# A change to a kernel

A Trainium2 kernel in Tile for eight cores. Each change is traced through the code before it is run; then its result is given, and at the end why.

## The inputs

From the reference program:

~~~python
D_MODEL = 2048
BATCH = 1
SEQ = 512
DEPTH = 1
GRID_W = 64
PLE_DIM = 256
HG_HEADS = 8
HG_DK = 128
HG_DV = 128
HG_W = HG_HEADS * HG_DK
HG_CHUNK = 64
NA_HEADS = 8
NA_HD = 128
NA_W = NA_HEADS * NA_HD
NA_KH = 8
NA_KW = 16
N_IN = 5 * HG_W + 4 * NA_W + 2 * D_MODEL
EPS = 1e-6
NEG = -1e30
F_MIN = 1e-6
kernel_name = "hybrid_hgrn2_natten_gated_encoder"
_SPLITS = [HG_W, 2 * HG_W, 3 * HG_W, 4 * HG_W, 5 * HG_W,
           5 * HG_W + NA_W, 5 * HG_W + 2 * NA_W, 5 * HG_W + 3 * NA_W,
           5 * HG_W + 4 * NA_W, 5 * HG_W + 4 * NA_W + D_MODEL]
_drawn_inputs = setup_float32
def setup_float32(seed: int = 0) -> dict:
    key = jax.random.key(0)
    ks = jax.random.split(key, 16)
    n = jax.random.normal
    f32 = jnp.float32
    return {
        "x": n(ks[0], (BATCH, SEQ, D_MODEL), f32),
        "p": n(ks[1], (DEPTH, BATCH, SEQ, PLE_DIM), f32),
        "norm_g": 1.0 + 0.02 * n(ks[2], (DEPTH, D_MODEL), f32),
        "w_in": n(ks[3], (DEPTH, D_MODEL, N_IN), f32) * D_MODEL ** -0.5,
        "hgrn_lb": n(ks[4], (DEPTH, 2, HG_W), f32),
        "hgrn_onorm": 1.0 + 0.02 * n(ks[5], (DEPTH, HG_DV), f32),
        "na_qnorm": 1.0 + 0.02 * n(ks[6], (DEPTH, NA_HD), f32),
        "na_knorm": 1.0 + 0.02 * n(ks[7], (DEPTH, NA_HD), f32),
        "na_rpb": 0.02 * n(ks[8], (DEPTH, NA_HEADS, 2 * NA_KH - 1, 2 * NA_KW - 1), f32),
        "w_branch_a": n(ks[9], (DEPTH, HG_W, D_MODEL), f32) * HG_W ** -0.5,
        "w_branch_b": n(ks[10], (DEPTH, NA_W, D_MODEL), f32) * NA_W ** -0.5,
        "w_out": n(ks[11], (DEPTH, D_MODEL, D_MODEL), f32) * D_MODEL ** -0.5,
        "ple_norm": 1.0 + 0.02 * n(ks[12], (DEPTH, D_MODEL), f32),
        "w_ple_gate": n(ks[13], (DEPTH, D_MODEL, D_MODEL), f32) * D_MODEL ** -0.5,
        "w_ple": n(ks[14], (DEPTH, PLE_DIM, D_MODEL), f32) * PLE_DIM ** -0.5,
    }
def setup_float32(seed=0):
    import zlib
    import numpy as np
    out = dict(_drawn_inputs(seed))
    spreads = {}
    factors = {'norm_g': 6.518,
     'hgrn_onorm': 24.705,
     'na_qnorm': 8.0,
     'na_knorm': 8.0,
     'na_rpb': 100.382,
     'ple_norm': 200.0,
     'w_ple_gate': 31.584,
     'p': 6.245,
     'w_ple': 6.248}
    for name, (base, spread) in spreads.items():
        noise = np.random.default_rng([zlib.crc32(name.encode()), seed]).standard_normal(out[name].shape)
        drawn = base * np.exp(spread * noise) if base else spread * noise
        out[name] = __import__('jax').numpy.asarray(drawn.astype(out[name].dtype))
    for name, factor in factors.items():
        out[name] = (out[name] * factor).astype(out[name].dtype)
    return out
def setup_inputs():
    return {k: jnp.asarray(v).astype(jnp.bfloat16) for k, v in setup_float32(0).items()}
~~~

## The kernel

This version passes the check below.

~~~python
import heapq
import itertools
import numpy as np
import ml_dtypes
import concourse.bass as bass
from concourse import mybir
BF = mybir.dt.bfloat16
FH = mybir.dt.float16
F32 = mybir.dt.float32
U8 = mybir.dt.uint8
AF = mybir.ActivationFunctionType
ALU = mybir.AluOpType
AX = mybir.AxisListType
ET = mybir.EngineType
ORDERED = {ET.PE, ET.Activation, ET.Pool, ET.SP, ET.DVE}
EPS = 1e-6
FMIN = 1e-6
NEG = -1e30
ALL8 = ("core_a", "core_b", "hbm")
PSCALE = 64.0
SSCALE = 2.0 ** -16
PERM = [8 * (15 - p % 16) + 7 - p // 16 for p in range(128)]
def input_shard_spec():
    return {
        "na_rpb": (None, ALL8, None, None),
        "w_branch_a": (None, None, ALL8),
        "w_branch_b": (None, None, ALL8),
        "w_out": (None, None, ALL8),
        "ple_norm": (None, ALL8),
        "w_ple_gate": (None, None, ALL8),
        "w_ple": (None, None, ALL8),
    }
def view(t, off, dims):
    a = t[:]
    return bass.AP(tensor=a.tensor, offset=a.offset + off, ap=[list(a.ap[0])] + [list(d) for d in dims])
def tables():
    s = np.arange(128)
    lv = np.zeros((128, 7, 128), np.uint8)
    for i in range(7):
        m = 1 << i
        lv[:, i, :] = ((s[:, None] // (2 * m)) == (s[None, :] // (2 * m))) & ((s[:, None] // m) != (s[None, :] // m))
    cm = np.zeros((128, 3, 32, 8), np.float32)
    for n, b in enumerate((0, 1, 3)):
        for q in range(128):
            c = 16 * b + q // 8
            c0 = min(max(c - 8, 0), 48)
            for j in range(32):
                cc = 16 * b - 8 + j
                if not (c0 <= cc < c0 + 16):
                    cm[q, n, j, :] = NEG
    return lv, cm[PERM].reshape(128, 768).astype(ml_dtypes.bfloat16)
def kernel(tc, ins, outs):
    nc = tc.nc
    out = outs[0]
    lvn, cmn = tables()
    lv_d = nc.inline_tensor(lvn.reshape(128, 896), name="lvmask")
    cm_d = nc.inline_tensor(cmn, name="colmask")
    idb_d = nc.inline_tensor(np.eye(128).astype(ml_dtypes.bfloat16), name="idbf")
    rev_d = nc.inline_tensor(np.eye(128)[PERM].astype(ml_dtypes.bfloat16), name="revbf")
    idh_d = nc.inline_tensor(np.eye(128).astype(np.float16), name="idfh")
    w_in = ins["w_in"]
    with (
        tc.sbuf_pool(name="c", bufs=1) as cp,
        tc.sbuf_pool(name="wp", bufs=4) as wp,
        tc.sbuf_pool(name="wk", bufs=2) as wk,
        tc.psum_pool(name="mm", bufs=3) as pmm,
        tc.psum_pool(name="lv", bufs=2) as plv,
        tc.psum_pool(name="ax", bufs=3) as pax,
        tc.tile_pool(name="dr", bufs=1, space=bass.MemoryType.DRAM) as dr,
    ):
        early = tc.sbuf_pool(name="early", bufs=1)
        ep = early.__enter__()
        with tc.manual_schedule(engines=ORDERED):
            nc.scalar.preload_act_table_set("sigmoid_and_others")
            nhalf = cp.tile([128, 4], F32, name="nhalf")
            nc.gpsimd.memset(nhalf[:], -0.5)
            rp = cp.tile([1, 512], BF, name="rp")
            nc.gpsimd.memset(rp[:], 0.0)
            idb = cp.tile([128, 128], BF, name="idb")
            idh = cp.tile([128, 128], FH, name="idh")
            prm = cp.tile([18, 128], BF, name="prm")
            prn = cp.tile([3, 128], BF, name="prn")
            xb = [ep.tile([128, 2048], BF, name=f"xb{b}") for b in range(4)]
            def load_x(b):
                nc.sync.dma_start(out=xb[b][:], in_=ins["x"][0, b * 128:(b + 1) * 128, :])
            zz = ep.tile([128, 128], FH, name="zz")
            nc.vector.memset(zz[:], 0.0)
            load_x(0)
            nc.sync.dma_start(out=idh[:], in_=idh_d[:])
            for b in range(1, 4):
                load_x(b)
            nc.scalar.dma_start(out=prm[0:16, :], in_=ins["norm_g"][0].rearrange("(k p) -> k p", p=128))
            nc.scalar.dma_start(out=prm[16:18, :], in_=ins["ple_norm"][0].rearrange("(k p) -> k p", p=128))
            nc.gpsimd.dma_start(out=prn[0:1, :], in_=ins["hgrn_onorm"][0:1, :])
            nc.gpsimd.dma_start(out=prn[1:2, :], in_=ins["na_qnorm"][0:1, :])
            nc.gpsimd.dma_start(out=prn[2:3, :], in_=ins["na_knorm"][0:1, :])
            nc.gpsimd.dma_start(out=rp[0:1, 16:481], in_=ins["na_rpb"][0].rearrange("h a b -> h (a b)"))
            pid = nc.sync.partition_id()
            def wcol(base, width=128):
                return w_in[0, :, bass.ds(pid * width + base, width)].rearrange("(k p) c -> p k c", p=128)
            wt = {}
            def load_w(nm, base):
                wt[nm] = wp.tile([128, 16, 128], BF, name="w_" + nm, tag="w")
                nc.sync.dma_start(out=wt[nm][:], in_=wcol(base))
            load_w("hf", 2048)
            load_w("hb", 3072)
            rpd = dr.tile([1, 512], BF, name="rpd")
            nc.sync.dma_start(out=rpd[:], in_=rp[:])
            lvm = cp.tile([128, 7, 128], U8, name="lvm")
            cmk = cp.tile([128, 3, 32, 8], BF, name="cmk")
            rev = cp.tile([128, 128], BF, name="rev")
            nc.sync.dma_start(out=lvm[:].rearrange("p a b -> p (a b)"), in_=lv_d[:])
            load_w("hq", 0)
            braw = cp.tile([128, 8, 32], BF, name="braw")
            ra = rpd[:]
            for r_ in range(8):
                nc.sync.dma_start(
                    out=braw[r_ * 16:(r_ + 1) * 16, :, :],
                    in_=bass.AP(tensor=ra.tensor, offset=ra.offset + 8 + 31 * r_, ap=[[1, 16], [31, 8], [1, 32]]))
            nc.sync.dma_start(out=cmk[:].rearrange("p a b c -> p (a b c)"), in_=cm_d[:])
            nc.sync.dma_start(out=rev[:], in_=rev_d[:])
            load_w("nq", 5120)
            load_w("nk", 6144)
            wv = wp.tile([128, 16, 256], BF, name="wv", tag="wm", bufs=3)
            nc.sync.dma_start(out=wv[:, :, 0:128], in_=wcol(1024))
            nc.sync.dma_start(out=wv[:, :, 128:256], in_=wcol(7168))
            ones = cp.tile([128, 128], BF, name="ones")
            nc.gpsimd.memset(ones[:], 1.0)
            epsb = cp.tile([128, 1], F32, name="epsb")
            nc.gpsimd.memset(epsb[:], EPS)
            qn = cp.tile([128, 512], FH, name="qn")
            kn = cp.tile([128, 640], FH, name="kn")
            nc.gpsimd.memset(kn[:, 0:64], 0.0)
            nc.gpsimd.memset(kn[:, 576:640], 0.0)
            vsh = cp.tile([128, 5, 128], FH, name="vsh")
            nc.gpsimd.memset(vsh[0:64, 0, :], 0.0)
            nc.gpsimd.memset(vsh[64:128, 4, :], 0.0)
            prt = cp.tile([128, 21], F32, name="prt")
            pg = cp.tile([128, 3], F32, name="pg")
            ss = cp.tile([128, 4], F32, name="ss")
            rs = cp.tile([128, 4], F32, name="rs")
            xs = [ep.tile([128, 2048], FH, name=f"xs{b}") for b in range(4)]
            sh = cp.tile([128, 4, 2], F32, name="sh")
            hT = [cp.tile([128, 512], FH, name=f"hT{k}") for k in range(16)]
            pp = pax.tile([128, 21], BF, name="pp", tag="ax")
            tps = [None] * 8
            RK = float(np.sqrt(2048.0))
            for k2 in range(8):
                pool, tag = ((pmm, "mm"), (plv, "lv"), (pax, "ax"))[(2, 2, 1, 1, 0, 0, 0, 2)[k2]]
                tps[k2] = pool.tile([128, 2, 512], FH, name="tp", tag=tag)
            def stats(b):
                c = 1120 if b == 3 else 1408
                nc.scalar.activation(xs[b][:, 0:c], xb[b][:, 0:c], AF.Square, accum_out=sh[:, b, 0:1])
                nc.vector.scalar_tensor_tensor(
                    out=xs[b][:, c:2048], in0=xb[b][:, c:2048], scalar=1.0, in1=xb[b][:, c:2048],
                    op0=ALU.mult, op1=ALU.mult, accum_out=sh[:, b, 1:2])
                nc.vector.scalar_tensor_tensor(out=ss[:, b:b + 1], in0=sh[:, b, 0:1], scalar=2048 * EPS, in1=sh[:, b, 1:2],
                                               op0=ALU.add, op1=ALU.add)
                nc.gpsimd.tensor_tensor(out=rs[:, b:b + 1], in0=ss[:, b:b + 1], in1=nhalf[:, 0:1], op=ALU.pow)
            def scale_t(b):
                for u in range(2):
                    us = slice(u * 1024, (u + 1) * 1024)
                    nc.vector.tensor_scalar(out=xs[b][:, us], in0=xb[b][:, us], scalar1=rs[:, b:b + 1], scalar2=RK,
                                            op0=ALU.mult, op1=ALU.mult)
                for k in range(16):
                    nc.tensor.transpose(tps[k // 2][:, k % 2, b * 128:(b + 1) * 128], xs[b][:, k * 128:(k + 1) * 128], idh[:])
            for _ in range(54):
                nc.tensor.transpose(tps[6][:, 1, 384:512], zz[:], zz[:])
            stats(0)
            nc.vector.tensor_copy(idb[:], idh[:])
            nc.tensor.transpose(pp[:, 0:18], prm[:], idb[0:18, 0:18])
            nc.vector.tensor_copy(prt[:, 0:18], pp[:, 0:18])
            stats(1)
            scale_t(0)
            stats(2)
            scale_t(1)
            stats(3)
            scale_t(2)
            scale_t(3)
            for k in range(16):
                if k // 2 in (0, 2, 3, 5, 6):
                    nc.vector.tensor_scalar(out=hT[k][:], in0=tps[k // 2][:, k % 2, :], scalar1=prt[:, k:k + 1], scalar2=None, op0=ALU.mult)
                else:
                    nc.scalar.activation(hT[k][:], tps[k // 2][:, k % 2, :], AF.Copy, scale=prt[:, k:k + 1])
            nc.vector.tensor_scalar(out=pg[:, 0:2], in0=prt[:, 16:18], scalar1=1.0 / PSCALE, scalar2=None, op0=ALU.mult)
        early.__exit__(None, None, None)
        late = tc.sbuf_pool(name="late", bufs=1, reuse_waits="tile")
        lp = late.__enter__()
        OA = cp.tile([128, 8, 512], FH, name="OA")
        OB = cp.tile([128, 8, 512], FH, name="OB")
        YH = [[cp.tile([128, 8, 256], FH, name=f"YH{h}{j}") for j in range(2)] for h in range(2)]
        XH = [[cp.tile([128, 8, 256], FH, name=f"XH{h}{j}") for j in range(2)] for h in range(2)]
        SQ = [cp.tile([128, 8, 4], FH, name=f"SQ{h}") for h in range(2)]
        OU = [lp.tile([128, 8, 256], BF, name=f"OU{b}") for b in range(4)]
        bufs = [OA, OB] + YH[0] + YH[1] + XH[0] + XH[1] + SQ + OU
        with (
            tc.collective(replica_groups=[list(range(8))], shared_outs=[t[:] for t in bufs], sems=len(bufs)) as cc,
            tc.manual_schedule(engines=ORDERED),
        ):
            def gather(i, mine):
                inc = cc.remote_dma_broadcast_einops(bufs[i][:], mine[:], remote_sem=cc.sems[i], repeat="R p f -> S p R f")
                cc.wait_inc(cc.sems[i], inc, acquire=[bufs[i][:]])
            clock = [0.0]
            pending = []
            serial = itertools.count()
            def at(delay, fn):
                heapq.heappush(pending, (clock[0] + delay, next(serial), fn))
            def tick(ns):
                clock[0] += ns
                while pending and pending[0][0] <= clock[0]:
                    heapq.heappop(pending)[2]()
            def drain():
                while pending:
                    t, _, fn = heapq.heappop(pending)
                    clock[0] = max(clock[0], t)
                    fn()
            def col_mm(w, c0=0):
                ps = pmm.tile([128, 512], F32, name="ps", tag="mm")
                for k in range(16):
                    nc.tensor.matmul(ps[:], w[:, k, c0:c0 + 128], hT[k][:], start=k == 0, stop=k == 15)
                    tick(263)
                return ps
            Ft = cp.tile([128, 2, 512], F32, name="Ft")
            Kt = cp.tile([128, 2, 512], FH, name="Kt")
            Qt = cp.tile([128, 2, 512], FH, name="Qt")
            for d, nm in enumerate(("hf", "hb")):
                ps = col_mm(wt[nm])
                nc.scalar.activation(Ft[:, d, :], ps[:], AF.Sigmoid)
                nc.scalar.activation(Kt[:, d, :], ps[:], AF.Sigmoid, scale=-1.0)
                nc.vector.tensor_scalar(out=Ft[:, d, :], in0=Ft[:, d, :], scalar1=FMIN, scalar2=None, op0=ALU.max)
                if d == 1:
                    load_w("hg", 4096)
            kd = cp.tile([128, 512], FH, name="kd")
            Fm = {1: Ft}
            for i in range(1, 8):
                m = 1 << i
                n = 512 // m
                Fm[m] = cp.tile([128, 2, n], F32, name=f"F{m}")
                src = Fm[m // 2]
                nc.gpsimd.tensor_tensor(
                    out=Fm[m][:], in0=view(src, 0, [[2 * n, 2], [2, n]]), in1=view(src, 1, [[2 * n, 2], [2, n]]), op=ALU.mult)
                if i == 1:
                    nc.gpsimd.tensor_tensor(out=kd[:], in0=Kt[:, 0, :], in1=Kt[:, 1, :], op=ALU.add)
            bias = [cp.tile([128, 32, 8], BF, name=f"bias{i}") for i in range(3)]
            pp = pax.tile([128, 3], BF, name="pp", tag="ax")
            nc.tensor.transpose(pp[:], prn[:], idb[0:3, 0:3])
            nc.vector.tensor_copy(prt[:, 18:21], pp[:])
            nc.vector.tensor_scalar(out=pg[:, 2:3], in0=prt[:, 19:20], scalar1=128.0 ** -0.5, scalar2=None, op0=ALU.mult)
            ps = col_mm(wt["hq"])
            load_w("ng", 8192)
            sq_ = cp.tile([128, 512], F32, name="sq_")
            nc.scalar.activation(sq_[:], ps[:], AF.Sigmoid)
            nc.scalar.preload_act_table_set("natural_log_exp_and_others")
            q0 = cp.tile([128, 512], FH, name="q0")
            nc.vector.tensor_tensor(out=q0[:], in0=ps[:], in1=sq_[:], op=ALU.mult)
            nc.vector.tensor_tensor(out=Qt[:, 1, :], in0=q0[:], in1=Ft[:, 0, :], op=ALU.mult)
            nc.vector.tensor_tensor(out=Qt[:, 0, :], in0=q0[:], in1=Ft[:, 1, :], op=ALU.mult)
            A = cp.tile([128, 4, 512], FH, name="A")
            def dblk():
                return view(A, 0, [[640, 4], [1, 128]])
            def diagonal():
                pd = plv.tile([128, 4, 128], F32, name="pd", tag="lv")
                for j in range(4):
                    sl = slice(j * 128, (j + 1) * 128)
                    nc.tensor.matmul(pd[:, j, :], kd[:, sl], q0[:, sl], start=True, stop=True)
                nc.vector.tensor_tensor(out=dblk(), in0=pd[:], in1=view(idh, 0, [[0, 4], [1, 128]]), op=ALU.mult)
                tick(300)
            def level(i):
                m = 1 << i
                nm_ = 512 // m
                if m <= 64:
                    pd = plv.tile([128, 4, 128], F32, name="pd", tag="lv")
                    for j in range(4):
                        for d in range(2):
                            o = m * (1 - d)
                            dims = [[2 * m, 64 // m], [1, m]]
                            nc.tensor.matmul(view(pd, 128 * j + o, dims), Kt[:, d, j * 128:(j + 1) * 128],
                                             view(Qt, 512 * (1 - d) + 128 * j + o, dims), start=True, stop=True)
                elif m == 128:
                    pd = plv.tile([128, 4, 128], F32, name="pd", tag="lv")
                    for n_, (s_, t_) in enumerate(((0, 1), (1, 0), (2, 3), (3, 2))):
                        d = 0 if s_ < t_ else 1
                        nc.tensor.matmul(pd[:, n_, :], Kt[:, d, s_ * 128:(s_ + 1) * 128],
                                         Qt[:, 1 - d, t_ * 128:(t_ + 1) * 128], start=True, stop=True)
                else:
                    for d in range(2):
                        pd = plv.tile([128, 2, 256], F32, name="pd2", tag="lv")
                        for s2 in range(2):
                            s_ = 2 * d + s2
                            t0 = 256 * (1 - d)
                            nc.tensor.matmul(pd[:, s2, :], Kt[:, d, s_ * 128:(s_ + 1) * 128],
                                             Qt[:, 1 - d, t0:t0 + 256], start=True, stop=True)
                        nc.scalar.copy(A[:, 2 * d:2 * d + 2, 256 * (1 - d):256 * (1 - d) + 256], pd[:])
                if m < 256:
                    F = Fm[m]
                    dq = [[2 * m, nm_ // 2], [1, m]]
                    db = [[2, nm_ // 2], [0, m]]
                    kf = view(Kt, 0, dq)
                    kb = view(Kt, 512 + m, dq)
                    qv = view(Qt, 0, [[512 + m, 2]] + dq)
                    nc.gpsimd.tensor_tensor(out=kf, in0=kf, in1=view(F, 1, db), op=ALU.mult)
                    nc.vector.tensor_tensor(out=qv, in0=qv, in1=view(F, nm_ + 1, [[-(nm_ + 1), 2]] + db), op=ALU.mult)
                    nc.vector.tensor_tensor(out=kb, in0=kb, in1=view(F, nm_, db), op=ALU.mult)
                if m <= 64:
                    nc.vector.copy_predicated(dblk(), view(lvm, 128 * i, [[0, 4], [1, 128]]), pd[:])
                elif m == 128:
                    nc.scalar.copy(view(A, 128, [[1280, 2], [384, 2], [1, 128]]),
                                   pd[:].rearrange("p (a b) t -> p a b t", a=2))
                clock[0] += 400
                if i < 8:
                    at(2000, lambda: level(i + 1))
                else:
                    at(1000, try_hg)
            st = {}
            def try_hg():
                if "V" in st:
                    hg_out()
                else:
                    at(500, try_hg)
            at(1500, diagonal)
            at(2900, lambda: level(0))
            def rstd(ps, then):
                sq = wk.tile([128, 512], BF, name="sq", tag="sq")
                nc.scalar.activation(sq[:], ps[:], AF.Square)
                def fin():
                    p2 = pax.tile([128, 512], F32, name="p2", tag="ax")
                    nc.tensor.matmul(p2[:], ones[:], sq[:], start=True, stop=True)
                    r = wk.tile([128, 512], F32, name="rstd", tag="rstd")
                    nc.scalar.activation(r[:], p2[:], AF.Ln, scale=1.0 / 128, bias=epsb[:])
                    nc.scalar.activation(r[:], r[:], AF.Exp, scale=-0.5)
                    tick(263)
                    at(1500, lambda: then(r))
                at(750, fin)
            def normed(ps, dst, gcol, then=None):
                def fin(r):
                    nc.vector.scalar_tensor_tensor(
                        out=dst.rearrange("p (c r) -> p c r", r=8), in0=ps[:].rearrange("p (r c) -> p c r", c=64), scalar=gcol,
                        in1=r[:].rearrange("p (r c) -> p c r", c=64), op0=ALU.mult, op1=ALU.mult)
                    if then:
                        at(900, then)
                return fin
            P = cp.tile([128, 4, 256], FH, name="P")
            PT = cp.tile([128, 4, 2, 128], FH, name="PT")
            mx = cp.tile([128, 4], F32, name="mx")
            l_ = cp.tile([128, 4], F32, name="l_")
            rl = cp.tile([128, 4], F32, name="rl")
            def scores(pb):
                s_ps = pax.tile([128, 2, 256], F32, name="s_ps", tag="ax")
                for bb in range(2):
                    b = pb * 2 + bb
                    bi = bias[(0, 1, 1, 2)[b]]
                    nc.tensor.matmul(s_ps[:, bb, :], qn[:, b * 128:(b + 1) * 128], kn[:, b * 128:b * 128 + 256], start=True, stop=False)
                    nc.tensor.matmul(s_ps[:, bb, :], rev[:], bi[:].rearrange("p c r -> p (c r)"), start=False, stop=True)
                tick(520)
                nc.vector.tensor_reduce(out=mx[:, 2 * pb:2 * pb + 2], in_=s_ps[:], axis=AX.X, op=ALU.max, negate=True)
                for bb in range(2):
                    b = pb * 2 + bb
                    nc.scalar.activation(P[:, b, :], s_ps[:, bb, :], AF.Exp, bias=mx[:, b:b + 1], accum_out=l_[:, b:b + 1])
                at(2000, lambda: soft(pb))
                if pb == 0:
                    at(1500, lambda: scores(1))
            def soft(pb):
                nc.vector.reciprocal(rl[:, 2 * pb:2 * pb + 2], l_[:, 2 * pb:2 * pb + 2])
                for bb in range(2):
                    b = pb * 2 + bb
                    nc.vector.tensor_scalar(out=P[:, b, :], in0=P[:, b, :], scalar1=rl[:, b:b + 1], scalar2=None, op0=ALU.mult)
                at(900, lambda: p_t(pb))
            def p_t(pb):
                pt = pax.tile([128, 2, 2, 128], FH, name="pt", tag="ax")
                for bb in range(2):
                    for h in range(2):
                        nc.tensor.transpose(pt[:, bb, h, :], P[:, pb * 2 + bb, h * 128:(h + 1) * 128], idh[:])
                nc.scalar.copy(PT[:, 2 * pb:2 * pb + 2], pt[:])
                tick(264)
            for nm, dst, gcol, then in (("nq", qn[:], pg[:, 2:3], None), ("nk", kn[:, 64:576], prt[:, 20:21], lambda: scores(0))):
                ps = col_mm(wt[nm])
                rstd(ps, normed(ps, dst, gcol, then))
                if nm == "nq":
                    for i in range(3):
                        nc.vector.tensor_tensor(out=bias[i][:], in0=braw[:].rearrange("p r c -> p c r"), in1=cmk[:, i, :, :], op=ALU.add)
                    wm = [wp.tile([128, 16, 256], BF, name=f"w_m{i}", tag="wm", bufs=3) for i in range(2)]
                    nc.sync.dma_start(out=wm[0][:], in_=wcol(9216, 256))
                    wa = wp.tile([128, 8, 256], BF, name="wa", tag="w")
                    nc.sync.dma_start(out=wa[:], in_=ins["w_branch_a"][0].rearrange("(k p) c -> p k c", p=128))
                else:
                    nc.sync.dma_start(out=wm[1][:], in_=wcol(11264, 256))
                    wb = wp.tile([128, 8, 256], BF, name="wb", tag="w")
                    nc.sync.dma_start(out=wb[:], in_=ins["w_branch_b"][0].rearrange("(k p) c -> p k c", p=128))
            wl = cp.tile([128, 2, 256], BF, name="wl")
            pb_ = cp.tile([128, 4, 256], BF, name="pb_")
            xc = cp.tile([128, 4, 256], BF, name="xc")
            nc.sync.dma_start(out=xc[:], in_=ins["x"][0, :, bass.ds(pid * 256, 256)].rearrange("(b p) c -> p b c", p=128))
            nc.sync.dma_start(out=pb_[:], in_=ins["p"][0, 0].rearrange("(b p) c -> p b c", p=128))
            nc.sync.dma_start(out=wl[:], in_=ins["w_ple"][0].rearrange("(k p) c -> p k c", p=128))
            V = cp.tile([128, 4, 128], FH, name="V")
            nvN = cp.tile([128, 4, 128], FH, name="nvN")
            vd = dr.tile([640, 128], FH, name="vd")
            va = vd[:]
            for jp in range(2):
                ps = pmm.tile([128, 2, 256], F32, name="psv", tag="mm")
                for jj in range(2):
                    j = jp * 2 + jj
                    for k in range(16):
                        nc.tensor.matmul(ps[:, jj, :], hT[k][:, j * 128:(j + 1) * 128], wv[:, k, :], start=k == 0, stop=k == 15)
                        tick(132)
                nc.scalar.copy(nvN[:, jp * 2:jp * 2 + 2, :], ps[:, :, 128:256])
                nc.scalar.copy(V[:, jp * 2:jp * 2 + 2, :], ps[:, :, 0:128])
                for rr in range(2):
                    nc.sync.dma_start(
                        out=bass.AP(tensor=va.tensor, offset=va.offset + (64 + 4 * jp + rr) * 128, ap=[[1024, 64], [256, 2], [1, 128]]),
                        in_=nvN[rr * 64:(rr + 1) * 64, 2 * jp:2 * jp + 2, :])
            nc.sync.dma_start(out=vsh[:, 1:4, :], in_=vd[128:512, :].rearrange("(j p) d -> p j d", p=128))
            nc.sync.dma_start(out=vsh[64:128, 0, :], in_=vd[64:128, :])
            nc.sync.dma_start(out=vsh[0:64, 4, :], in_=vd[512:576, :])
            wo = wp.tile([128, 16, 256], BF, name="wo", tag="wm", bufs=3)
            nc.sync.dma_start(out=wo[:], in_=ins["w_out"][0].rearrange("(k p) c -> p k c", p=128))
            obm = cp.tile([128, 512], FH, name="obm")
            oam = cp.tile([128, 512], FH, name="oam")
            obs = lp.tile([128, 512], F32, name="obs")
            def pv():
                obp = pax.tile([128, 512], F32, name="obp", tag="ax")
                for b in range(4):
                    for h in range(2):
                        nc.tensor.matmul(obp[:, b * 128:(b + 1) * 128], vsh[:, b + h, :], PT[:, b, h, :], start=h == 0, stop=h == 1)
                nc.vector.tensor_copy(obs[:], obp[:])
                st["obs"] = True
                tick(530)
            at(6000, pv)
            def hg_out():
                op = pax.tile([128, 512], F32, name="op", tag="ax")
                for s_ in range(4):
                    nc.tensor.matmul(op[:], V[:, s_, :], A[:, s_, :], start=s_ == 0, stop=s_ == 3)
                tick(1050)
                def fin(r):
                    on = lp.tile([128, 512], F32, name="on")
                    nc.vector.scalar_tensor_tensor(out=on[:], in0=op[:], scalar=prt[:, 18:19], in1=r[:], op0=ALU.mult, op1=ALU.mult)
                    st["on"] = on
                rstd(op, fin)
            st["V"] = True
            def silu_gate(nm):
                ps = col_mm(wt[nm])
                return ps
            def silu_fin(nm, ps):
                sg = wk.tile([128, 512], F32, name="sg", tag="rstd")
                nc.scalar.activation(sg[:], ps[:], AF.Sigmoid)
                g = lp.tile([128, 512], F32, name="g_" + nm)
                nc.vector.tensor_tensor(out=g[:], in0=ps[:], in1=sg[:], op=ALU.mult)
                return g
            psa = silu_gate("hg")
            psb = silu_gate("ng")
            drain()
            nc.scalar.preload_act_table_set("sigmoid_and_others")
            g = silu_fin("hg", psa)
            nc.vector.tensor_tensor(out=oam[:], in0=st["on"][:], in1=g[:], op=ALU.mult)
            gather(0, oam)
            g = silu_fin("ng", psb)
            nc.vector.tensor_tensor(
                out=obm[:].rearrange("p (r c) -> p r c", c=64), in0=obs[:].rearrange("p (c r) -> p r c", r=8),
                in1=g[:].rearrange("p (r c) -> p r c", c=64), op=ALU.mult)
            gather(1, obm)
            pT = cp.tile([128, 2, 512], BF, name="pT")
            pw = lp.tile([128, 4, 256], F32, name="pw")
            def ple(kk):
                tp = pax.tile([128, 512], BF, name="tpp", tag="ax")
                for b in range(4):
                    nc.tensor.transpose(tp[:, b * 128:(b + 1) * 128], pb_[:, b, kk * 128:(kk + 1) * 128], idb[:])
                nc.vector.tensor_copy(pT[:, kk, :], tp[:])
            def ple2(b2):
                ps = pax.tile([128, 2, 256], F32, name="pwp", tag="ax")
                for bb in range(2):
                    b = b2 * 2 + bb
                    for kk in range(2):
                        nc.tensor.matmul(ps[:, bb, :], pT[:, kk, b * 128:(b + 1) * 128], wl[:, kk, :], start=kk == 0, stop=kk == 1)
                nc.vector.tensor_copy(pw[:, b2 * 2:b2 * 2 + 2, :], ps[:])
            at(4000, lambda: ple(0))
            at(5000, lambda: ple(1))
            at(7000, lambda: ple2(0))
            at(9000, lambda: ple2(1))
            sm = [[None, None], [None, None]]
            for i in range(2):
                for j in range(2):
                    ps = col_mm(wm[i], j * 128)
                    sm[i][j] = lp.tile([128, 512], FH, name=f"sm{i}{j}")
                    nc.scalar.activation(sm[i][j][:], ps[:], AF.Sigmoid)
                if i == 0:
                    wg = wp.tile([128, 16, 256], BF, name="wg", tag="wm", bufs=3)
                    nc.sync.dma_start(out=wg[:], in_=ins["w_ple_gate"][0].rearrange("(k p) c -> p k c", p=128))
            drain()
            for h in range(2):
                hs = slice(h * 256, (h + 1) * 256)
                for j in range(2):
                    tt = []
                    for i, (w, O) in enumerate(((wa, OA), (wb, OB))):
                        py = (pax, pmm)[i].tile([128, 256], F32, name="py", tag=("ax", "mm")[i])
                        for r_ in range(8):
                            nc.tensor.matmul(py[:], w[:, r_, j * 128:(j + 1) * 128], O[:, r_, hs], start=r_ == 0, stop=r_ == 7)
                        t1 = wk.tile([128, 256], F32, name="t1", tag=f"t{i}")
                        nc.vector.tensor_tensor(out=t1[:], in0=py[:], in1=sm[i][j][:, hs], op=ALU.mult)
                        tt.append(t1)
                    ym = wk.tile([128, 256], FH, name="ym", tag="ym")
                    nc.vector.tensor_tensor(out=ym[:], in0=tt[0][:], in1=tt[1][:], op=ALU.add)
                    gather(2 + 2 * h + j, ym)
            KS = list(range(0, 16, 2)) + list(range(1, 16, 2))
            xt = [None, None]
            x2h = [wk.tile([128, 2, 256], FH, name="x2h", tag="x2h") for h in range(2)]
            sqx = [wk.tile([128, 2, 256], BF, name="sqx", tag="sqx") for h in range(2)]
            r2 = [wk.tile([128, 2], F32, name="r2", tag="r2") for h in range(2)]
            def ssq_out(h):
                psq = pax.tile([128, 2], F32, name="psq", tag="ax")
                for tb in range(2):
                    for j in range(2):
                        nc.tensor.matmul(psq[:, tb:tb + 1], sqx[h][:, j, tb * 128:(tb + 1) * 128], ones[:, 0:1], start=j == 0, stop=j == 1)
                sm_ = wk.tile([128, 4], FH, name="sm_", tag="sm_")
                nc.vector.tensor_scalar(out=sm_[:, 0:2], in0=psq[:], scalar1=SSCALE, scalar2=None, op0=ALU.mult)
                nc.vector.scalar_tensor_tensor(out=sm_[:, 2:4], in0=psq[:], scalar=SSCALE, in1=sm_[:, 0:2],
                                               op0=ALU.mult, op1=ALU.subtract)
                gather(10 + h, sm_)
                xt[h] = plv.tile([128, 2, 256], FH, name="xt", tag="lv")
                for tb in range(2):
                    for j in range(2):
                        nc.tensor.transpose(xt[h][:, tb, j * 128:(j + 1) * 128], x2h[h][:, j, tb * 128:(tb + 1) * 128], idh[:])
            def rs2(h):
                s2 = wk.tile([128, 2], F32, name="s2", tag="s2")
                nc.vector.tensor_reduce(out=s2[:], in_=SQ[h][:].rearrange("p r (l t) -> p t r l", t=2), axis=AX.XY, op=ALU.add)
                nc.vector.tensor_scalar(out=s2[:], in0=s2[:], scalar1=1.0 / (2048 * PSCALE * PSCALE * SSCALE), scalar2=EPS / (PSCALE * PSCALE),
                                        op0=ALU.mult, op1=ALU.add)
                nc.gpsimd.tensor_tensor(out=r2[h][:], in0=s2[:], in1=nhalf[:, 0:2], op=ALU.pow)
            for h in range(2):
                for j in range(2):
                    cs = slice(j * 128, (j + 1) * 128)
                    px = pmm.tile([128, 256], F32, name="px", tag="mm")
                    for n_, k in enumerate(KS):
                        nc.tensor.matmul(px[:], wo[:, k, cs], YH[h][k % 2][:, k // 2, :], start=n_ == 0, stop=n_ == 15)
                        if n_ == 0:
                            for tb in range(2):
                                nc.tensor.matmul(px[:, tb * 128:(tb + 1) * 128], xc[:, 2 * h + tb, cs], idb[:], start=False, stop=False)
                        if n_ == 9 and h == 1 and j == 0:
                            ssq_out(0)
                    xm = wk.tile([128, 256], FH, name="xm", tag="xm")
                    nc.scalar.activation(xm[:], px[:], AF.Copy, scale=pg[:, j:j + 1])
                    gather(6 + 2 * h + j, xm)
                    nc.vector.tensor_copy(x2h[h][:, j, :], px[:])
                    nc.vector.tensor_tensor(out=sqx[h][:, j, :], in0=x2h[h][:, j, :], in1=x2h[h][:, j, :], op=ALU.mult)
            for h in range(2):
                for tb in range(2):
                    b = 2 * h + tb
                    pz = pmm.tile([128, 256], F32, name="pz", tag="mm")
                    for n_, k in enumerate(KS):
                        nc.tensor.matmul(pz[:], XH[h][k % 2][:, k // 2, tb * 128:(tb + 1) * 128], wg[:, k, :], start=n_ == 0, stop=n_ == 15)
                        if n_ == 8 and b == 0:
                            ssq_out(1)
                            rs2(0)
                        if n_ == 8 and b == 2:
                            rs2(1)
                    gz = wk.tile([128, 256], F32, name="gz", tag="t0")
                    nc.scalar.activation(gz[:], pz[:], AF.Sigmoid, scale=r2[h][:, tb:tb + 1])
                    t3 = wk.tile([128, 256], F32, name="t3", tag="t1")
                    nc.vector.tensor_tensor(out=t3[:], in0=gz[:], in1=pw[:, b, :], op=ALU.mult)
                    om = wk.tile([128, 256], BF, name="om", tag="om")
                    nc.vector.tensor_tensor(out=om[:], in0=t3[:], in1=xt[h][:, tb, :], op=ALU.add)
                    gather(12 + b, om)
                    nc.sync.dma_start(out=out[0, b * 128:(b + 1) * 128, :].rearrange("p (r c) -> p r c", r=8), in_=OU[b][:])
        late.__exit__(None, None, None)
~~~

## The check

Each version is built for the chip and then run in the instruction-level simulator with its race detector on. The run must end, and the outputs must be finite and agree with the reference within bounds. A version can fail by a data race, a semaphore race, a deadlock, NaN or inf, wrong values, a read of memory that it has not written, or a refusal by the build. The simulator fills memory that was never written with NaN and refuses most reads of bytes that still belong to an earlier tile. Tile gives a tile its slot at its first write; tiles of one tag take their slots in the order in which the code first writes them, while other ready work may be reordered; a deadlock over slots is found when the kernel is built.

## Change 1, to the kernel above

~~~diff
--- before.py
+++ after.py
@@ -148,12 +148,13 @@
             for k2 in range(8):
                 pool, tag = ((pmm, "mm"), (plv, "lv"), (pax, "ax"))[(2, 2, 1, 1, 0, 0, 0, 2)[k2]]
                 tps[k2] = pool.tile([128, 2, 512], FH, name="tp", tag=tag)
-            def stats(b):
+            def square(b):
                 c = 1120 if b == 3 else 1408
                 nc.scalar.activation(xs[b][:, 0:c], xb[b][:, 0:c], AF.Square, accum_out=sh[:, b, 0:1])
                 nc.vector.scalar_tensor_tensor(
                     out=xs[b][:, c:2048], in0=xb[b][:, c:2048], scalar=1.0, in1=xb[b][:, c:2048],
                     op0=ALU.mult, op1=ALU.mult, accum_out=sh[:, b, 1:2])
+            def rsqrt(b):
                 nc.vector.scalar_tensor_tensor(out=ss[:, b:b + 1], in0=sh[:, b, 0:1], scalar=2048 * EPS, in1=sh[:, b, 1:2],
                                                op0=ALU.add, op1=ALU.add)
                 nc.gpsimd.tensor_tensor(out=rs[:, b:b + 1], in0=ss[:, b:b + 1], in1=nhalf[:, 0:1], op=ALU.pow)
@@ -164,18 +165,28 @@
                                             op0=ALU.mult, op1=ALU.mult)
                 for k in range(16):
                     nc.tensor.transpose(tps[k // 2][:, k % 2, b * 128:(b + 1) * 128], xs[b][:, k * 128:(k + 1) * 128], idh[:])
-            for _ in range(54):
-                nc.tensor.transpose(tps[6][:, 1, 384:512], zz[:], zz[:])
-            stats(0)
+            def busy(n):
+                for _ in range(n):
+                    nc.tensor.transpose(tps[6][:, 1, 384:512], zz[:], zz[:])
+            busy(42)
+            square(0)
             nc.vector.tensor_copy(idb[:], idh[:])
             nc.tensor.transpose(pp[:, 0:18], prm[:], idb[0:18, 0:18])
+            rsqrt(0)
             nc.vector.tensor_copy(prt[:, 0:18], pp[:, 0:18])
-            stats(1)
+            busy(12)
+            square(1)
             scale_t(0)
-            stats(2)
+            busy(7)
+            rsqrt(1)
+            square(2)
             scale_t(1)
-            stats(3)
+            busy(7)
+            rsqrt(2)
+            square(3)
             scale_t(2)
+            busy(4)
+            rsqrt(3)
             scale_t(3)
             for k in range(16):
                 if k // 2 in (0, 2, 3, 5, 6):
@@ -364,7 +375,7 @@
                 for bb in range(2):
                     b = pb * 2 + bb
                     nc.vector.tensor_scalar(out=P[:, b, :], in0=P[:, b, :], scalar1=rl[:, b:b + 1], scalar2=None, op0=ALU.mult)
-                at(900, lambda: p_t(pb))
+                at(2200, lambda: p_t(pb))
             def p_t(pb):
                 pt = pax.tile([128, 2, 2, 128], FH, name="pt", tag="ax")
                 for bb in range(2):
~~~

### Trace

1. The diff, hunk by hunk.
- Hunk 1 splits `stats(b)`: `square(b)` keeps the two squaring instructions (xb, xs, sh), and `rsqrt(b)` keeps the sum and the pow (sh, ss, rs).
- Hunk 2 replaces the 54 filler transposes by `busy(n)` with 42, 12, 7, 7 and 4, all into `tps[6][:, 1, 384:512]`. It also reorders square, rsqrt and scale_t, and puts `rsqrt(0)` between the `pp` transpose and the copy to `prt`.
- Hunk 3 changes the delay of `p_t` from 900 to 2200. It moves the place of `pt` (tag "ax") and of the writes to PT in program order.

2. Does every `rs` column exist before `scale_t` reads it? The new order is square0, rsqrt0, square1, scale0, rsqrt1, square2, scale1, rsqrt2, square3, scale2, rsqrt3, scale3. `rsqrt(b)` reads `sh[:, b, 0:1]` (ScalarE) and `sh[:, b, 1:2]` (VectorE), both written by the preceding `square(b)`. The pow on GpSimd writes `rs[:, b:b+1]`, and `scale_t(b)` follows it for b = 0 to 3. `nhalf` is memset at the top. Tile orders each producer before its reader across the engines, so no column is read early.

3. Does the square's scratch output survive into the scaled `xs`? `square(b)` writes junk into `xs[b]`, ScalarE 0:c and VectorE c:2048. `scale_t(b)` overwrites 0:1024 and 1024:2048 with xb·rs·RK. It needs rs[b], which needs both accumulator outputs, and the tile's own WAW dependence holds as well. `square(b+1)` touches only `xs[b+1]`. No clash.

4. Can the later fillers destroy real transposes? The real destination is `tps[k // 2][:, k % 2, b*128:(b+1)*128]`. Half 1 of tps[6], columns 384:512, belongs only to k = 13, b = 3.
- busy(42) and busy(12) run before scale_t(0).
- The two busy(7) run after scale_t(0) and scale_t(1), when half 1 holds real data in columns 0:128 and then 0:256.
- busy(4) runs after scale_t(2), with data in 0:384.

None of those columns is written by the filler. The last writer of 384:512 is scale_t(3) at k = 13, after busy(4) on the same queue. The Trainium skill's TensorE page says that matmuls start and complete in program order, so the real data lands last.

5. Does a filler transpose disturb neighbouring data through the accumulate bits? The Trainium skill's PSUM page says that a transpose of 2-byte elements never accumulates and clears the bank's bits, not its data. The output is 128 unit-step fp16 elements starting at byte 1024+768 of the bank, so every pair is an aligned word. Nothing accumulates in tps[6], because all its writers are transposes. The neighbours keep their data.

6. Does another engine touch the bank of tps[6] while fillers run? It is read only in the hT loop, for k = 12 and 13, after scale_t(3). The only other PSUM read in this phase is `prt[:, 0:18], pp[:, 0:18]`, in an "ax" bank, while tps[6] lies in "mm". There is no bank collision.

7. Slots of "ax" (bufs=3) in the early phase: four tiles, pp, tps[0], tps[1] and tps[7]. First writes go pp, then tps[0], tps[1] and tps[7] inside scale_t(0). tps[7] (k = 14) waits for pp's last reader, the VectorE copy to prt. That copy now stands behind the sum of rsqrt(0), which waits for square(0) on ScalarE. Nothing in that chain waits for a PE instruction later than the pp transpose, and the copy is ahead of scale_t(0) on VectorE. No cycle. In "mm", tps[6] is first, then tps[4] and tps[5]: three slots, three tiles.

8. `zz` is read until busy(4), later than before. It is memset by VectorE before anything else and lies in `early`. The late pool has `reuse_waits="tile"`, and `early.__exit__` follows all the fillers, so a late tile on those bytes waits for the last PE read. The idb copy still precedes the pp transpose.

9. Hunk 3: does p_t(1) come before `pv` reads PT, and where does it land? The clock is run by hand.
- hf, hb and hq end at 12624. diagonal is due 14124 and level(0) 15524. During nq, diagonal runs at 14202 (to 14502) and level(0) at 15554 (to 15954); nq ends at 17532.
- During nk, level(1) runs at 18058, then rstd's fin (to 18721); normed nq runs at 20299, level(2) at 20562 (to 20962). nk ends at 22803, its fin due 23553.
- V loop, steps of 132: level(3) at trip 2, fin of nk at trip 3 (to 23862), normed nk at trip 15 (25446), level(4) at trip 16 (to 25978), scores(0) at trip 19 (26374 to 26894). soft(0) is due 28894 and scores(1) 28394.
- Trip 28 (28082): level(5) to 28482, then scores(1). Its tick to 29002 runs soft(0) nested, so p_t(0) is due 31202 (29902 before). soft(1) is due 31002.
- Trip 40 (30586): level(6) to 30986. Trip 41 (31118): soft(1), so p_t(1) is due 33318. Trip 42 (31250): p_t(0), to 31514.
- Trip 54 (33098): level(7) to 33498, then p_t(1) to 33762. Trip 64 ends at 35082.

`at(6000, pv)` is therefore due 41082. p_t(1) was traced at 33498, so all four blocks of PT are written before pv's matmuls.

10. Slots of "ax" in that stretch: p2(nq), p2(nk), s_ps(0), s_ps(1), pt(0), pt(1), op, p2, obp. The sequence of first writes is the one the shorter delay gives. pt(0) needs p2(nk) free, whose only reader is the Ln issued at trip 3. pt(1) needs s_ps(0), read by the max and Exp inside scores(0). op, at about 37060, needs s_ps(1), read in scores(1). Every release stands earlier in program order on its engine, so nothing can wait in a circle.

11. p_t now falls inside psv's second tile: p_t(0) in jj = 0 (trips 33 to 48), p_t(1) in jj = 1. psv lies in "mm" and pt in "ax", so the bit clearing by the fp16 transposes reaches only pt's own bank. psv's sum is intact. p_t reads P as scaled by soft, traced earlier for both pb. Its ScalarE copy needs no particular function table, since the ScalarE page says copy is in every set.

12. After that, level(8) runs at 35608 (to 36008), try_hg is due 37008 and finds V, hg_out runs at 37060 and its fin at 38899. `on` is set at 40740 and pv at 41266. drain() clears the rest before `st["on"]` and obs are used. The gathers and their semaphores are untouched.

13. Weighing: the operands and shapes are those already used and no space grows. The riskiest new access is the filler write to tps[6] between real transposes; it is closed by the b = 3 column range and by scale_t(3) following busy(4) on PE. The later p_t is closed by 33498 against 41082. No fault was found; the forecast is that the version passes.

Verdict before the run: it passes the check (chance of passing: 95 in 100).

### Result

The version passed the check.

## Why change 1 passed

A near version deadlocked:

~~~text
concourse.bass_interp.DeadlockException: Deadlock detected!
Tile pp_213 (needed by I-314, InstMatmult from kernel.py::180) is waiting for a slot of tag 'ax' of pool 'ax' (bufs=3); all of that tag's slots are held by tp_214, tp_215, tp_221.
Tile w_nk_172 (needed by I-173, InstDMACopy from kernel.py::104) is waiting for a slot of tag 'w' of pool 'wp' (bufs=4); all of that tag's slots are held by w_hb_149, w_hf_147, w_hq_157, w_nq_170.
If the tiles on a line above must be live at the same time, raise bufs= for their tag or give some of them another tag.
[cut]
~~~

From that version to this one:

~~~diff
--- before.py
+++ after.py
@@ -169,7 +169,11 @@
                 for _ in range(n):
                     nc.tensor.transpose(tps[6][:, 1, 384:512], zz[:], zz[:])
-            busy(56)
+            busy(42)
             square(0)
+            nc.vector.tensor_copy(idb[:], idh[:])
+            nc.tensor.transpose(pp[:, 0:18], prm[:], idb[0:18, 0:18])
             rsqrt(0)
+            nc.vector.tensor_copy(prt[:, 0:18], pp[:, 0:18])
+            busy(12)
             square(1)
             scale_t(0)
@@ -177,6 +181,4 @@
             rsqrt(1)
             square(2)
-            nc.vector.tensor_copy(idb[:], idh[:])
-            nc.tensor.transpose(pp[:, 0:18], prm[:], idb[0:18, 0:18])
             scale_t(1)
             busy(7)
@@ -187,5 +189,4 @@
             rsqrt(3)
             scale_t(3)
-            nc.vector.tensor_copy(prt[:, 0:18], pp[:, 0:18])
             for k in range(16):
                 if k // 2 in (0, 2, 3, 5, 6):
~~~

The easiest place to break is the pair of small `pp` instructions beside the tag "ax", which has bufs=3 and four early tiles: `pp`, `tps[0]`, `tps[1]`, `tps[7]`. The three `tps` tiles are held until the `hT` loop reads them, after `scale_t(3)`.

Here `nc.tensor.transpose(pp[:, 0:18], prm[:], idb[0:18, 0:18])` stands before `scale_t(0)`, so `pp` takes its slot first. Its only reader, the copy to `prt`, is also ahead of `scale_t(0)` on VectorE and depends on no later PE instruction. The slot therefore comes free for `tps[7]`.

The near version first wrote `pp` after `scale_t(0)`, which had already given all three slots to `tps[0]`, `tps[1]` and `tps[7]`; the message lists the holders as tp_214, tp_215, tp_221. The `pp` transpose stood on the ordered PE queue before the transposes of `scale_t(1)` to `scale_t(3)`. The slots could come free only after those, and those could not pass `pp`: a cycle. The w_nk line is likely a consequence, since the slots of tag "w" free only after column matmuls further down PE.

The deciding rule, a slot at first write and tiles of one tag in code order, comes from the check's text; the message confirms it. The fillers stay harmless because only b = 3 uses their columns and `scale_t(3)` follows `busy(4)`.

On a chip. No chip run of this version is shown, and a pass in the simulator leaves that open.

The trace in hindsight. Step 7 decided it: it counted four tiles against three slots, took `pp` as first written, and closed the wait of `tps[7]` with the copy ahead of `scale_t(0)`. That is the place where the near version deadlocked. The recount of steps 9 and 12 gives the same values: p_t(1) traced at 33498, `pv` due 41082 and traced at 41266. Step 8 rested on the unseen working of `reuse_waits="tile"`; the pass settles that doubt for the simulator only.

To carry over. When a small PSUM tile's first write moves among writes of long-held tiles of the same tag, count the slots in first-write order. Check that the instruction waiting for a slot does not stand, on an ordered engine, ahead of the work that must finish before that slot is released.
